# A change to a kernel

A Trainium2 kernel in raw Bass. Each change is traced through the code before it is run; then its result is given, and at the end why.

## The inputs

From the reference program:

~~~python
D_MODEL = 1024
BATCH = 1
SEQ = 512
DEPTH = 1
DEC_BATCH = 8
DEC_SEQ = 4
PAST_LEN = 1024
PAGE_SIZE = 128
EPS = 1e-6
SSD_HEAD_DIM = 64
SSD_INNER = D_MODEL
SSD_HEADS = SSD_INNER // SSD_HEAD_DIM
SSD_GROUPS = 4
SSD_HPG = SSD_HEADS // SSD_GROUPS
SSD_STATE = 128
SSD_CONV = 4
SSD_CHUNK = 128
SSD_CONV_DIM = SSD_INNER + 2 * SSD_GROUPS * SSD_STATE
ATT_HEADS = 8
ATT_HEAD_DIM = 128
ATT_KV_HEADS = 2
ATT_GROUP = ATT_HEADS // ATT_KV_HEADS
IDX_HEADS = 8
IDX_DIM = 64
TOPK_MAX = 256
Q_BLOCK = 128
N_BUCKETS = 32
MAX_DISTANCE = 128
SC_WIDTH = D_MODEL
SC_KERNEL = 3
N_EXPERT_GROUPS = 4
EXPERTS_PER_GROUP = 8
N_EXPERTS = N_EXPERT_GROUPS * EXPERTS_PER_GROUP
EXPERT_FF = 256
TOP_K_EXPERTS = 2
N_IN = sum(IN_SIZES)
kernel_name = "hybrid_ssd_dsa_shortconv_hmoe_step"
F32 = jnp.float32
~~~

The reference program's inputs, by name, type and shape:

~~~text
x_prompt: float32 [1, 512, 1024]
x_sample: float32 [8, 4, 1024]
c_prompt: float32 [1, 1024]
c_sample: float32 [8, 1024]
cache_k: float32 [1, 80, 128, 2, 128]
cache_v: float32 [1, 80, 128, 2, 128]
cache_kidx: float32 [1, 80, 128, 64]
state_ssm: float32 [1, 8, 16, 64, 128]
state_ssm_conv: float32 [1, 8, 3, 2048]
state_sc_conv: float32 [1, 8, 2, 1024]
page_table: int32 [8, 8]
ada_w: float32 [1, 1024, 6144]
ada_b: float32 [1, 6144]
norm1_w: float32 [1, 1024]
norm2_w: float32 [1, 1024]
w_in: float32 [1, 1024, 11352]
ssm_conv_w: float32 [1, 4, 2048]
ssm_conv_b: float32 [1, 2048]
ssm_dt_bias: float32 [1, 16]
ssm_a_log: float32 [1, 16]
ssm_d: float32 [1, 16]
ssm_norm_w: float32 [1, 1024]
sc_conv_w: float32 [1, 3, 1024]
rel_bias: float32 [32, 8]
w_out_ssm: float32 [1, 1024, 1024]
w_out_att: float32 [1, 1024, 1024]
w_out_sc: float32 [1, 1024, 1024]
w_o: float32 [1, 1024, 1024]
router_group_w: float32 [1, 1024, 4]
router_expert_w: float32 [1, 1024, 32]
exp_w_gate: float32 [1, 32, 1024, 256]
exp_w_up: float32 [1, 32, 1024, 256]
exp_w_down: float32 [1, 32, 256, 1024]
final_norm_w: float32 [1024]
~~~

## The kernel

This version passes the check below. Parts that the changes do not touch are left out, as marked.

~~~python
from collections import defaultdict
from contextlib import ExitStack
import numpy as np
import concourse.bass as bass
from concourse import mybir
F32 = mybir.dt.float32
I32 = mybir.dt.int32
U32 = mybir.dt.uint32
ACT = mybir.ActivationFunctionType
ALU = mybir.AluOpType
AX = mybir.AxisListType.X
P = 128
D = 1024
DC = D // P
SEQ = 512
QT = SEQ // P
NB, NS = 8, 4
NEW = NB * NS
NT = SEQ + NEW
HALF = NT // 2
NSEQ = 1 + NB
# ... lines 22 to 50 left out
RING = 8
T_ADA = 0
T_KI = 16
T_QI = T_KI + 1
# ... lines 55 to 72 left out
def shape_constants():
# ... lines 74 to 76 left out
    same = new_b[:, None] == new_b[None, :]
# ... lines 78 to 82 left out
    put("ident", np.eye(P))
    put("ones", np.ones((P, P)))
# ... lines 85 to 114 left out
for _name, _w in (("ada_b", 48), ("norm1", 8), ("norm2", 8), ("final", 8), ("conv_w", XBC * K_SSD),
                  ("conv_b", XBC), ("sc_w", 8 * K_SC), ("dt_bias", H_SSD), ("a_log", H_SSD), ("d_skip", 8),
                  ("ssm_norm", 8), ("rel_bias", H_ATT), ("c", DC * NSEQ), ("router", DC * 36),
# ... lines 118 to 123 left out
        self.eng, self.sem, self.counts = eng, sem, counts
# ... lines 125 to 131 left out
    def at(self, start, *dims, parts=P, base=0):
        n = int(np.prod(dims))
        assert start + n <= self.size, (start, dims, self.size)
        v = self.t[base:base + parts, start:start + n]
        if len(dims) == 2:
            v = v.rearrange("p (a b) -> p a b", b=dims[1])
        if len(dims) == 3:
            v = v.rearrange("p (a b c) -> p a b c", b=dims[1], c=dims[2])
        return v
def build(nc, ins, outs):
    ctx = ExitStack()
    with ctx:
        in_use = []
        def sem(name):
            in_use.append(nc.alloc_semaphore(name=name))
            return in_use[-1]
# ... lines 148 to 155 left out
        A = Arena(ctx.enter_context(nc.sbuf_tensor("arena", [P, size], F32)), size)
# ... lines 157 to 161 left out
        def const(name, parts=P):
            at, w = CONST_AT[name]
            return A.at(a_const + at, w, parts=parts)
# ... lines 165 to 167 left out
        mods = A.at(take(48 * NSEQ), 48, NSEQ)
        gain = A.at(take(2 * DC * NSEQ), 2, DC, NSEQ)
        c_silu = A.at(take(DC * 32), DC, 32)
        eps_col = A.at(take(2), 2)
        small = A.at(take(5 * 24), 5, 24)
        a_ring = take(RING * 1024)
        ring = A.at(a_ring, RING, DC * P)
# ... lines 175 to 177 left out
        xT = A.at(a_x, DC, NT)
# ... lines 179 to 187 left out
        part2 = A.at(a_xb + 4096, 2, HALF)
        wsum2 = A.at(a_xb + 4096 + NT, 2, 4, 512)
        t_h2 = [A.at(a_z + 4 * HALF * i, 4, HALF) for i in range(4)]
# ... lines 191 to 199 left out
        psum = ctx.enter_context(nc.psum_tensor("psum", [P, 8, 512], F32))
        pair = [psum[:, 2 * i:2 * i + 2, 0:HALF] for i in range(4)]
        QUARTERS = tuple((NEW * j, NEW) for j in range(4))
        QUARTER = NT // 4
        def quarters(ap):
            return ap.rearrange("p (q n) -> p q n", q=4)
        def square_sum(pe, sq, c, bank):
            for q in range(4):
                mm = pe.matmul(psum[32 * q:32 * q + 32, bank, 0:QUARTER], lhsT=const("ones")[:, 0:32],
                               rhs=sq[:, c, q * QUARTER:(q + 1) * QUARTER], start=(c == 0), stop=(c == DC - 1))
            return mm
        def spread_quarters(pe, rows, bank):
            for q in range(4):
                lo = 32 * q
                mm = pe.matmul(psum[:, bank + q, 0:QUARTER],
                               lhsT=const("ident")[lo:lo + 32, lo:lo + 1].to_broadcast([32, P]),
                               rhs=rows[lo:lo + 32, :], start=True, stop=True)
            return mm
        def halves(ap):
            return ap.rearrange("p (h n) -> p h n", h=2)
# ... lines 220 to 224 left out
        w_full = [sem(f"w_full{i}") for i in range(RING)]
        w_used = sem("w_used")
        def load_tile(sp, n):
            if n >= RING:
                sp.wait_ge(w_used, n - RING + 1)
            sp.dma_start(ring[:, n % RING, :], ins["weights"][n]).then_inc(w_full[n % RING], 16)
        def load_tiles(sp, a, b):
            b = min(b, T_END)
            while a < b and (a % RING or b - a < RING):
                load_tile(sp, a)
                a += 1
            if a < b:
                with sp.Fori(a // RING, b // RING) as r:
                    for s in range(RING):
                        if a > 0:
                            sp.wait_ge(w_used, r * RING + (s - RING + 1))
                        sp.dma_start(ring[:, s, :], ins["weights"][bass.ds(r * RING + s, 1)].rearrange(
                            "a p n -> (a p) n")).then_inc(w_full[s], 16)
                for n in range(b // RING * RING, b):
                    load_tile(sp, n)
        def tile_ready(pe, n):
            pe.wait_ge(w_full[n % RING], 16 * (n // RING + 1))
        def w_of(n, c, a=0, b=P):
            return ring[:, n % RING, c * P + a:c * P + b]
        def modulation_half(pe, first, bank, c2):
            for j in range(4):
                mm = pe.matmul(psum[32 * j:32 * j + 32, bank, :], lhsT=c_silu[:, 2 * j + c2, :],
                               rhs=ring[:, (first + j) % RING, c2 * 512:c2 * 512 + 512],
                               start=(c2 == 0), stop=(c2 == 1))
            return mm
        def gain_of(dve, link, k, name):
            link(dve.tensor_scalar(gain[:, k], mods[:, 24 * k + 8:24 * k + 16, :], 1.0, None, ALU.add))
            link(dve.tensor_tensor(gain[:, k], gain[:, k],
                                   param(name).unsqueeze(2).to_broadcast([P, DC, NSEQ]), ALU.mult))
        def project(pe, n, out, act):
            for c in range(DC):
                for h in range(2):
                    mm = pe.matmul(out[:, h, :], lhsT=w_of(n, c), rhs=act[:, c, h * HALF:(h + 1) * HALF],
                                   start=(c == 0), stop=(c == DC - 1))
            return mm
        def block_of(act, k, h):
            return act[:, 4 * k:4 * k + 4, h * HALF:(h + 1) * HALF]
# ... lines 267 to 274 left out
        def tile_halves(n):
            return [ring[:, (n + i) % RING, 512 * k:512 * k + 512] for i in range(2) for k in range(2)]
        def weight_sum(dve, n, sums, k, link):
            a11, a12, a21, a22 = tile_halves(n)
            if k == 0:
                for i in (n, n + 1):
                    dve.wait_ge(w_full[i % RING], 16 * (i // RING + 1))
# ... lines 282 to 288 left out
                took(dve.tensor_tensor(c[0], u[0], at, ALU.add))
            elif k == 2:
                took(dve.tensor_tensor(u[0], u[0], at, ALU.add))
            elif k == 3:
                took(dve.tensor_tensor(u[1], u[0], at, ALU.add))
            elif k == 4:
                took(dve.tensor_tensor(c[2], u[1], at, ALU.add))
            elif k == 5:
                dve.tensor_tensor(c[3], u[1], at, ALU.add)
                took(dve.tensor_tensor(u[0], u[0], at, ALU.add))
            else:
                took(dve.tensor_tensor(c[1], u[0], at, ALU.add))
        def blocks_of(two):
            return [two[:, m, h * HALF:(h + 1) * HALF] for m in range(2) for h in range(2)]
        def seven_operands(n, sums, act, t):
            a11, a12, _, a22 = tile_halves(n)
            return ((a11, block_of(act, 0, 0)), (a12, block_of(act, 1, 0)), (sums[:, 1], t[1]), (sums[:, 2], t[2]),
                    (a22, t[3]), (sums[:, 0], t[0]), (sums[:, 3], block_of(act, 1, 1)))
        s_in, s_x, s_csilu, s_modps, s_gain = (sem(n) for n in (
# ... lines 308 to 314 stand in the diff
        near = A.at(a_x + 4 * NT, H_ATT, 2 * P)
        s_eps, s_mrow1 = sem("eps_ready"), sem("modulation_rows1")
        mrow1 = A.at(a_tmp, T_KI * P)
        s_pad = sem("c_silu_padded")
        s_out = sem("out_written")
        outs_written = [0]
        def write(eng, dst, src):
# ... lines 322 to 328 stand in the diff
        s_prod2, s_took2, s_wsum2, s_asum2 = (sem(n) for n in (
            "half_products2", "products_read2", "weight_sums2", "act_sums2"))
        TWO = [(T_QI, qiT[:, 0:2, :]), (T_QI + 2, qiT[:, 2:4, :]), (T_K, kT)] + [
            (T_Q + 2 * j, qT[:, 2 * j:2 * j + 2, :]) for j in range(4)]
        def bank_of_two(w, k):
            return psum[:, (7 * w + k + 3) % 4, 0:HALF]
        s_wisel, s_wi, s_sl, s_srelu, s_sscore, s_scopy = (sem(n) for n in (
            "wi_spread", "wi_ready", "new_index_logits", "new_relu_ready", "new_score_summed", "new_score_out"))
        v_link2 = sem("dve_link2")
        relu_scale = D_IDX ** -0.5 * H_IDX ** -0.5
        page_tab = ctx.enter_context(nc.sbuf_tensor("page_tab", [1, NB * PAGES], I32))
        rb = A.at(a_tmp, 2, 512)
        rs = A.at(a_tmp + 1024, 4, 512)
        a_in = a_tmp + 3264 + 3 * W_SC
        qs = A.at(a_in, NB // 2 * 32)
        wi_rows = A.at(a_in + 128, 2, NEW)
        narrowT = A.at(a_in + 192, NT, parts=24, base=64)
        IDX_UNITS = [(qt, h) for qt in range(1, QT) for h in range(H_IDX)]
        IDX_AT = [6 * (j // 2) + 4 * (j % 2) for j in range(9)]
        s_kiout = sem("index_keys_out")
        s_smps, s_smout, s_kidup = sem("small_turned"), sem("small_out"), sem("index_keys_twice")
        KC = [(0, 512), (512, 512), (1024, NEW)]
        with nc.Block() as block:
# ... lines 352 to 363 stand in the diff
                act.wait_ge(s_par, 16)
                act.activation(c_silu[:, :, 0:NSEQ], param("c").rearrange("p (c n) -> p c n", n=NSEQ),
                               ACT.Silu).then_inc(s_csilu, 1)
                act.wait_ge(s_x, 16)
                for c in range(DC):
# ... lines 369 to 375 stand in the diff
                    act.activation(mrow1[:, g * 512:g * 512 + 512], psum[:, 2 + g, :],
                                   ACT.Copy).then_inc(s_mrow1, 1)
                act.wait_ge(s_gain, 1)
                for c in range(DC):
                    act.wait_ge(s_xn, c + 1)
                    act.activation(hT[:, c, 0:SEQ], sqT[:, c, 0:SEQ], ACT.Identity,
                                   bias=mods[:, c, 0:1], scale=gain[:, 0, c, 0:1]).then_inc(s_h, 1)
            @block.tensor
            def _(pe):
# ... lines 385 to 399 stand in the diff
                    modulation_half(pe, 4 * g, 2 + g, 1).then_inc(w_used, 4)
                for n in range(T_KI):
                    pe.wait_ge(s_mrow1, n // 4 + 1)
                    mm = pe.matmul(psum[:, 7, n * NSEQ:(n + 1) * NSEQ], lhsT=mrow1[:, n * P:n * P + P],
                                   rhs=const("stack")[:, 0:NSEQ], start=True, stop=True)
                mm.then_inc(s_modps, 1)
            @block.vector
            def _(dve):
                link = link_of(dve, v_link1)
# ... lines 409 to 417 stand in the diff
                    param("ada_b")[:, 0:T_KI].unsqueeze(2).to_broadcast([P, T_KI, NSEQ]), ALU.add))
                gain_of(dve, link, 0, "norm1")
                dve.sem_inc(s_gain, 1)
                dve.wait_ge(s_xn, DC)
                for c in range(DC):
                    new = sqT[:, c, SEQ:NT].rearrange("p (b t) -> p b t", t=NS)
                    link(dve.tensor_tensor(new, new, gain[:, 0, c, 1:NSEQ].unsqueeze(2).to_broadcast(
                        [P, NB, NS]), ALU.mult))
                    dve.tensor_tensor(hT[:, c, SEQ:NT].rearrange("p (b t) -> p b t", t=NS), new,
                                      mods[:, c, 1:NSEQ].unsqueeze(2).to_broadcast([P, NB, NS]),
                                      ALU.add).then_inc(s_hs, 1)
            @block.sync
            def _(sp):
                sp.dma_start(page_tab[:], ins["page_table"]).then_inc(s_pt, 16)
                load_tiles(sp, T_KI + RING, T_Q)
                sp.wait_ge(s_ev2, 1)
                write(sp, outs["ki"], kiT[0:D_IDX, :])
                load_tiles(sp, T_Q, T_Z + RING)
                sp.wait_ge(s_took2, 7 * 3)
                write(sp, outs["k"], kT)
                sp.wait_ge(s_ev2, 4)
# ... lines 439 to 454 left out
            def _(pe):
                def two_tiles(w, between=()):
                    n = TWO[w][0]
                    for k, (wv, x) in enumerate(seven_operands(n, wsum2[:, w % 2], hT, t_h2)):
# ... lines 459 to 479 left out
                        else:
                            mm.then_inc(w_used, 2)
# ... lines 482 to 484 left out
                tile_ready(pe, T_KI)
                for c in range(DC):
                    pe.wait_ge(s_h, c + 1)
                    pe.wait_ge(s_hs, c + 1)
                    for h in range(2):
                        mm = pe.matmul(pair[0][:, h, :], lhsT=w_of(T_KI, c), rhs=hT[:, c, h * HALF:(h + 1) * HALF],
                                       start=(c == 0), stop=(c == DC - 1))
                mm.then_inc(w_used, 1)
# ... lines 493 to 497 left out
                for i in range(5):
                    for lo, n in (((0, P),) if i < 4 else QUARTERS):
                        mm = pe.matmul(psum[lo:lo + n, 6, 24 * i:24 * i + 24], lhsT=narrowT[:, P * i:P * i + n],
                                       rhs=const("ident")[64:88, 64:88], start=True, stop=True)
# ... lines 502 to 522 left out
                mm.then_inc(w_used, 2)
                def index_unit(k):
                    qt, h = IDX_UNITS[k]
                    lo, w = 64 * (h % 2), (qt + 1) * P
# ... lines 527 to 536 left out
                    pe.matmul(psum[:, 4 + k % 4, 0:w], lhsT=qiT[lo:lo + 64, h // 2, qt * P:qt * P + P],
                              rhs=kiT[lo:lo + 64, 0:w], start=True, stop=True).then_inc(s_pl, 1)
# ... lines 539 to 541 left out
            def _(act):
                def out(src, dst):
                    return act.activation(dst, src, ACT.Copy)
                act.wait_ge(w_used, T_KI + 1)
                out(pair[0][0:D_IDX], halves(kiT[0:D_IDX, :])).then_inc(s_kiout, 1)
                out(pair[0][64:88], halves(narrowT)).then_inc(s_ev2, 1)
                act.wait_ge(s_kiout, 1)
                act.dma_start(kiT[D_IDX:P, :], kiT[0:D_IDX, :]).then_inc(s_kidup, 16)
                act.wait_ge(s_xn, DC)
# ... lines 551 to 553 left out
                act.dma_start(rel_dram[:, :, 0:REL], rel_sb.unsqueeze(1).to_broadcast([H_ATT, P, REL])).then_inc(
# ... lines 555 to 559 left out
                for u in range(3):
# ... lines 561 to 564 left out
                    else:
                        act.wait_ge(w_used, T_V + 2)
# ... lines 567 to 575 left out
            def _(dve):
# ... lines 577 to 594 left out
                def two_blocks(w, between=()):
                    n, dst = TWO[w]
                    for k in range(7):
                        if k < 6:
                            dve.wait_ge(s_prod2, 6 * w + k + 1)
                        else:
                            dve.wait_ge(w_used, n + 2)
# ... lines 602 to 648 left out
            def seq_new(row, start, seg, lo, hi):
                return row[:, start:start + NB * seg].rearrange("p (b s) -> p b s", s=seg)[:, :, lo:hi]
# ... lines 651 to 667 left out
            def _(sp):
                load_tiles(sp, T_Z + RING, T_Z + RING + 48)
                sp.wait_ge(s_state, XBC)
                sp.dma_start(outs["conv"], conv_state).then_inc(s_convout, 16)
                load_tiles(sp, T_Z + RING + 48, T_SHORT + RING)
# ... lines 673 to 692 left out
            def _(pe):
# ... lines 694 to 699 left out
                def turn(k):
# ... lines 701 to 704 left out
                    for j in range(qt + 1):
                        mm = pe.transpose(psum[:, 5, j * P:j * P + P], sp4[:, k % 3, j * P:j * P + P],
                                          const("ident"))
# ... lines 708 to 718 left out
                def modulation(g):
# ... lines 720 to 726 left out
                    modulation_half(pe, first, 7, 0)
                    mm = modulation_half(pe, first, 7, 1)
                    mm.then_inc(w_used, 4)
                def modulation_turn(g):
                    pe.wait_ge(s_mrow, g + 1)
                    for q in range(4):
                        mm = pe.matmul(psum[:, 7, q * NSEQ:(q + 1) * NSEQ], lhsT=mrow[:, q * P:q * P + P],
                                       rhs=const("stack")[:, 0:NSEQ], start=True, stop=True)
                    mm.then_inc(s_mturn, 1)
                def new_logits(kc):
# ... lines 737 to 743 left out
                    for b4 in range(4 if kc < 2 else 1):
                        for a in range(2):
                            lo, bank = 64 * a, 4 + 2 * (kc > 0) + a
                            if kc < 2:
                                mm = pe.matmul(psum[32 * b4:32 * b4 + 32, bank, 0:w],
                                               lhsT=qs[lo:lo + 64, 32 * b4:32 * b4 + 32],
                                               rhs=kidx[lo:lo + 64, b4, at:at + w], start=True, stop=True)
                            else:
                                mm = pe.matmul(psum[:, bank, 0:w], lhsT=qs[lo:lo + 64, :],
                                               rhs=kiT[lo:lo + 64, SEQ:NT], start=True, stop=True)
# ... lines 754 to 763 left out
                for u in range(N_MAIN):
# ... lines 765 to 783 left out
                    project(pe, main_tile(u), pair[u % 2], hT).then_inc(w_used, 1)
# ... lines 785 to 788 left out
            def _(act):
                rest = SEQ - HALF
                def tile_out(u):
                    src = pair[u % 2]
                    act.wait_ge(w_used, main_tile(u) + 1)
                    if u < 8:
                        act.activation(halves(zT[:, u, :]), src, ACT.Copy).then_inc(s_ev3, 1)
                    elif u < 24:
                        m = u - 8
                        act.activation(xb[:, m, 3:3 + HALF], src[:, 0, :], ACT.Copy)
                        act.activation(xb[:, m, 3 + HALF:3 + SEQ], src[:, 1, 0:rest], ACT.Copy)
                        act.activation(seq_new(xb[:, m, :], SEG_P, SEG_S, 3, 7),
                                       src[:, 1, rest:HALF].rearrange("p (b t) -> p b t", t=NS),
                                       ACT.Copy).then_inc(s_ev3, 1)
                    else:
# ... lines 804 to 806 left out
                        act.activation(halves(tsc[:, m % 2, i, :]), src, ACT.Copy).then_inc(s_ev3, 1)
# ... lines 808 to 820 left out
                for u in range(N_MAIN + 1):
# ... lines 822 to 843 left out
                    if u % 6 == 0 and u:
                        g = u // 6 - 1
                        act.wait_ge(w_used, ada_tile(g) + 4)
# ... lines 847 to 849 left out
                    if 0 <= k < NU:
                        w = (A_UNITS[k][0] + 1) * P
                        act.wait_ge(s_max, k + 1)
                        act.activation(sp4[:, k % 3, 0:w], sp4[:, k % 3, 0:w], ACT.Exp, bias=nmax[:, k:k + 1],
# ... lines 854 to 859 left out
            def _(dve):
# ... lines 861 to 875 left out
                def normalise(k):
# ... lines 877 to 879 left out
                    link(dve.reciprocal(esum[:, k:k + 1], esum[:, k:k + 1]))
# ... lines 881 to 932 left out
                def modulation_out(g):
                    dve.wait_ge(s_mturn, g + 1)
                    at = T_KI + 4 * g
                    dve.tensor_tensor(
                        mods[:, at:at + 4, :], psum[:, 7, 0:4 * NSEQ].rearrange("p (m n) -> p m n", n=NSEQ),
                        param("ada_b")[:, at:at + 4].unsqueeze(2).to_broadcast([P, 4, NSEQ]),
# ... lines 939 to 997 left out
            sg5 = A.at(a_q + 10 * NT, 2, HALF)
# ... lines 999 to 1025 left out
            def _(pe):
                pe.sem_inc(s_kvused, 2)
                def short_half(j):
# ... lines 1029 to 1032 left out
                    for k, bank, act_of in places if j else places[::-1]:
# ... lines 1034 to 1037 left out
                        for c in range(DC):
                            mm = pe.matmul(psum[:, bank, 0:HALF], lhsT=w_of(n, c),
                                           rhs=act_of[:, c, h * HALF:(h + 1) * HALF],
                                           start=(c == 0), stop=(c == DC - 1))
                        mm.then_inc(w_used if h else s_shps, 1)
                short_half(0)
                pe.wait_ge(s_qz, 1)
                for a in range(2):
# ... lines 1046 to 1073 left out
                    for j in range(PAGES):
                        pe.transpose(psum[:, 3 + j // 4, (j % 4) * P:(j % 4) * P + P],
                                     ss5[:, j * P:j * P + P], const("ident"))
                    pe.transpose(psum[0:NEW, 6, 2 * P:3 * P], ss5[:, PAST:KEYS], const("ident")).then_inc(s_st, 1)
# ... lines 1078 to 1095 left out
                    for kv in range(KV):
                        mm = pe.transpose(psum[:, 6, 256 + kv * P:256 + kv * P + P], o5[:, kv * DH:kv * DH + DH],
                                          const("ident"))
                    mm.then_inc(s_ot, 1)
            @block.scalar
            def _(act):
                def sigmoid(j):
                    m = j // 2
                    if j % 2:
                        act.wait_ge(w_used, T_SHORT + j + 1)
# ... lines 1106 to 1109 left out
                    act.activation(sg5[:, j % 2, :], psum[:, 7 if j else 3, 0:HALF], ACT.Sigmoid).then_inc(s_shsig, 1)
                    if j % 2:
                        load_tile(act, T_SHORT + RING + j - 1)
                        load_tile(act, T_SHORT + RING + j)
# ... lines 1114 to 1118 left out
                for a in range(2):
# ... lines 1120 to 1122 left out
                    act.activation(ss5, ss5, ACT.Exp, bias=st5[:, 2 * a:2 * a + 1],
# ... lines 1124 to 1145 left out
            def _(dve):
                link = link_of(dve, v_link5)
                dve.wait_ge(s_nearl, 16 * 4)
                def gated(j):
# ... lines 1150 to 1153 left out
                    dve.tensor_tensor(short5[:, m % 2, h * HALF:(h + 1) * HALF], sg5[:, h, :],
                                      psum[:, 5, 0:HALF], ALU.mult).then_inc(s_short, 1)
                for a in range(2):
# ... lines 1157 to 1165 left out
                    link(dve.tensor_tensor(
                        ss5[:, PAST:KEYS].rearrange("p (b t) -> p b t", t=NS),
                        flat[:, PAST:KEYS].rearrange("p (b t) -> p b t", t=NS),
                        snear[:, P:P + NS].unsqueeze(1).to_broadcast([P, NB, NS]), ALU.add))
# ... lines 1170 to 1172 left out
                    link(dve.reciprocal(st5[:, 2 * a + 1:2 * a + 2], st5[:, 2 * a + 1:2 * a + 2]))
# ... lines 1174 to 1176 left out
        retire([*w_full, w_used, s_out, *s_shout])
# ... lines 1178 to 1206 left out
        s_xn = sem("new_compact")
# ... lines 1208 to 1231 left out
        def decays_of(a, gp, j):
            return dec7[:, 8 * gp:8 * gp + 8, 4 * a + j].unsqueeze(2).to_broadcast([P, 8, P_SSD])
# ... lines 1234 to 1250 left out
        t_z = [A.at(a_wg + 4096 + 4 * HALF * i, 4, HALF) for i in range(4)]
        t_h = [A.at(a_x + 4 * HALF * i, 4, HALF) for i in range(4)]
        part8 = A.at(a_s6 + 2656, 2, HALF)
        sgw = A.at(a_xb + 8 * W_XB, 2, NT)
        tmw = A.at(a_s6 + 1024, 2, NT)
        assert a_wg + 4096 + 16 * HALF <= size
# ... lines 1257 to 1262 left out
        def pairs_of(e):
            k = 0 if e < 3 else 2 * (e % 2)
            return pair[k], pair[k + 1]
        with nc.Block() as block:
            @block.gpsimd
            def _(pool):
# ... lines 1269 to 1271 left out
                last.then_inc(s_xn, 1)
                pool.tensor_copy(shift_new.rearrange("p c (b t) -> p c b t", t=NS),
                                 mods[:, 24:32, 1:NSEQ].unsqueeze(3).to_broadcast([P, DC, NB, NS])).then_inc(s_shn, 1)
            @block.sync
            def _(sp):
                sp.dma_start(states, ins["state"].rearrange("n (b d) -> n b d", b=NB)).then_inc(s_st6, 16)
                load_tiles(sp, T_MERGE + RING, T_MERGE + 2 * RING)
# ... lines 1279 to 1281 left out
            def _(act):
# ... lines 1283 to 1286 left out
                act.activation(sp_e, sp_e, ACT.Ln, bias=1.0).then_inc(s_e6, 1)
# ... lines 1288 to 1292 left out
                def early_out(k):
                    act.wait_ge(s_early, k + 1)
                    act.activation(early[:, k // 2, (k % 2) * HALF:(k % 2 + 1) * HALF],
                                   psum[:, (2, 7)[k % 2], 0:HALF], ACT.Copy).then_inc(s_earlyout, 1)
# ... lines 1297 to 1313 left out
            def _(pe):
                def early_half(k):
# ... lines 1316 to 1319 left out
                    for c in range(DC):
                        mm = pe.matmul(psum[:, (2, 7)[k % 2], 0:HALF], lhsT=w_of(n, c),
                                       rhs=act_of[:, c, (k % 2) * HALF:(k % 2 + 1) * HALF],
                                       start=(c == 0), stop=(c == DC - 1))
                    mm.then_inc(s_early, 1)
                    if k % 2:
                        pe.wait_ge(s_early, k + 1)
                        pe.sem_inc(w_used, 1)
                early_half(0)
                pe.wait_ge(s_dt, 1)
                for i in range(5):
                    m = P if i < 4 else NEW
                    for k, (whole, new) in enumerate((("upto", "upto_new"), ("after", "after_new"))):
                        lhsT = const(whole) if i < 4 else const(new, NEW)
                        at = 80 * k + H_SSD * i
                        for lo, n in (((0, P),) if i < 4 else QUARTERS):
                            mm = pe.matmul(psum[lo:lo + n, 3, at:at + H_SSD], lhsT=lhsT, rhs=adt[0:m, i, :],
                                           start=True, stop=True)
                mm.then_inc(s_small6, 1)
                def turn(i):
# ... lines 1340 to 1342 left out
                    for m in range(8):
                        mm = pe.transpose(psum[:, m // 4, (m % 4) * P:(m % 4) * P + P],
                                          xb[:, m, i * P:i * P + P], const("ident"))
                    mm.then_inc(s_t6, 1)
                def turn_b(i):
                    pe.wait_ge(s_xdt, i + 1)
                    for m in range(4):
                        mm = pe.transpose(psum[:, 0, m * P:m * P + P], xb[:, 8 + m, i * P:i * P + P],
                                          const("ident"))
                    mm.then_inc(s_t6b, 1)
                def decays(k):
# ... lines 1354 to 1362 left out
                    for j in range(HPG):
                        h = HPG * g + j
                        mm = pe.matmul(psum[:, 4 + k % 2, j * P:j * P + P],
                                       lhsT=adt[:, i, h:h + 1].to_broadcast([P, P]), rhs=const("upto"),
                                       start=True, stop=True)
                    mm.then_inc(s_csb, 1)
                def ys(k):
# ... lines 1370 to 1374 left out
                    for j in range(HPG):
                        h = HPG * g + j
                        lo = 64 * (h % 2)
                        out = psum[lo:lo + 64, 6, (j // 2) * P:(j // 2) * P + P]
# ... lines 1379 to 1385 left out
                def new_turns():
                    pe.wait_ge(s_xn, 1)
# ... lines 1388 to 1390 left out
                    for m in range(12):
                        for lo, n in QUARTERS:
                            mm = pe.matmul(psum[lo:lo + n, m // 4, (m % 4) * P:(m % 4) * P + P], lhsT=xn[:, m, :],
                                           rhs=const("ident"), start=True, stop=True)
# ... lines 1395 to 1400 left out
                    for h in range(H_SSD):
                        mm = pe.matmul(psum[:, 4, h * NEW:h * NEW + NEW],
                                       lhsT=adt[0:NEW, 4, h:h + 1].to_broadcast([NEW, P]),
# ... lines 1404 to 1420 left out
            def _(dve):
                link = link_of(dve, v_link6)
                link(dve.tensor_tensor(dt5, small[:, :, 0:H_SSD],
                                       param("dt_bias").unsqueeze(1).to_broadcast([P, 5, H_SSD]), ALU.add))
# ... lines 1425 to 1429 left out
                dve.scalar_tensor_tensor(adt, dt5, -1.0, a_neg.unsqueeze(1).to_broadcast([P, 5, H_SSD]),
# ... lines 1431 to 1434 left out
                def pre(k):
                    i, g = C_UNITS[k]
                    if g == 0:
# ... lines 1438 to 1443 left out
                        link(dve.tensor_tensor(
                            heads(xdt), psum[:, 0:2, :].rearrange("p a (h n) -> p (a h) n", n=P_SSD),
                            dt5[:, i, :].unsqueeze(2).to_broadcast([P, H_SSD, P_SSD]), ALU.mult))
                        dve.tensor_tensor(heads(xdtd), heads(xdt),
                                          dte[:, i, :].unsqueeze(2).to_broadcast([P, H_SSD, P_SSD]),
# ... lines 1449 to 1453 left out
                    link(dve.tensor_tensor(
                        e, psum[:, 4 + k % 2, :].rearrange("p (j n) -> p j n", n=P),
                        cs5[:, i, HPG * g:HPG * g + HPG].unsqueeze(2).to_broadcast([P, HPG, P]),
# ... lines 1457 to 1459 left out
                def mid(k):
# ... lines 1461 to 1465 left out
                    dve.tensor_tensor(ch, ch, xb[:, 12 + g, i * P:i * P + P].unsqueeze(1).to_broadcast(
                        [P, HPG, P]), ALU.mult)
                    dve.tensor_tensor(e, e, (cbm, cbm2)[k % 2].unsqueeze(1).to_broadcast([P, HPG, P]),
                                      ALU.mult).then_inc(s_mid, 1)
                def spread_new():
                    dve.wait_ge(s_cm0, 1)
                    dve.wait_ge(s_xn, 1)
# ... lines 1473 to 1477 left out
                def post(k):
# ... lines 1479 to 1486 left out
                    if i:
                        link(dve.tensor_tensor(heads(st), heads(st), ecl[:, k % 2, :].unsqueeze(2).to_broadcast(
# ... lines 1489 to 1502 left out
            def _(pool):
                pool.wait_ge(s_csb, NCU)
                pool.wait_ge(s_xn, 1)
# ... lines 1506 to 1513 left out
            def _(pe):
# ... lines 1515 to 1532 left out
                for h in range(H_SSD):
                    lo = 64 * (h % 2)
                    mm = pe.matmul(psum[lo:lo + 64, 6, (h // 2) * NEW:(h // 2) * NEW + NEW],
# ... lines 1536 to 1538 left out
                def shift_logits():
                    for c in range(DC):
                        pe.matmul(psum[:, 0, 0:36], lhsT=mods[:, 24 + c, 0:1].to_broadcast([P, P]),
# ... lines 1542 to 1583 left out
            def _(dve):
# ... lines 1585 to 1588 left out
                link(dve.tensor_tensor(e3, psum[0:NEW, 4, :].rearrange("p (h n) -> p h n", n=NEW),
                                       cs5[0:NEW, 4, :].unsqueeze(2).to_broadcast([NEW, H_SSD, NEW]),
                                       ALU.subtract))
                dve.tensor_scalar(e7, e7, 0.0, None, ALU.min).then_inc(s_c7, 1)
                dve.tensor_tensor(cb7, psum[0:NEW, 3, 0:G_SSD * NEW].rearrange("p (g n) -> p g n", n=NEW),
                                  const("upto_new", NEW).unsqueeze(1).to_broadcast([NEW, G_SSD, NEW]), ALU.mult)
                bc = lambda a: a[:, 4, :].unsqueeze(2).to_broadcast([P, H_SSD, P_SSD])
# ... lines 1596 to 1598 left out
                for g in range(G_SSD):
                    at = g * HPG * NEW
                    e_g = e7[:, at:at + HPG * NEW].rearrange("p (j n) -> p j n", n=NEW)
                    last = dve.tensor_tensor(e_g, e_g, cb7[:, g, :].unsqueeze(1).to_broadcast(
# ... lines 1603 to 1606 left out
                link(dve.tensor_tensor(yn, xn[:, 0:8, :], param("d_skip").unsqueeze(2).to_broadcast(
# ... lines 1608 to 1632 left out
            def _(sp):
# ... lines 1634 to 1636 left out
                load_tiles(sp, T_MERGE + 2 * RING, T_END)
            @block.scalar
            def _(act):
                def sigmoid(e):
                    act.wait_ge(w_used, T_MERGE + 2 * (EARLY + e) + 2)
                    if e >= 2:
                        act.wait_ge(s_pd, e - 1)
                    act.activation(halves(sg8[:, e % 2, :]), pairs_of(e)[1], ACT.Sigmoid).then_inc(s_sig, 1)
# ... lines 1645 to 1651 left out
                for e in range(2):
                    sigmoid(e)
                    for g in (2 * e, 2 * e + 1):
# ... lines 1655 to 1657 left out
                        act.activation(halves(rs8[:, g % 2, :]), pair[2 + g % 2], ACT.Sqrt,
                                       bias=eps_col[:, 0:1], scale=1.0 / 256).then_inc(s_std8, 1)
# ... lines 1660 to 1665 left out
            def _(pe):
                pe.wait_ge(s_sud, 12)
                for e in range(LATE):
# ... lines 1669 to 1672 left out
                    for k, (out, act_of) in enumerate(zip(pairs_of(e), (A.at(a_q, 8, NT), hT))):
# ... lines 1674 to 1676 left out
                        project(pe, u + k, out, act_of).then_inc(w_used, 1)
                    if e < 2:
                        for g in (2 * e, 2 * e + 1):
# ... lines 1680 to 1683 left out
                            for m in (2 * g, 2 * g + 1):
                                pe.wait_ge(s_sq8, m + 1)
                                for h in range(2):
                                    mm = pe.matmul(pair[2 + g % 2][:, h, :], lhsT=const("ones"),
                                                   rhs=sq8[:, m, h * HALF:(h + 1) * HALF],
                                                   start=(m % 2 == 0), stop=(m % 2 == 1))
                            mm.then_inc(s_ss8, 1)
                for w in range(N_SEVEN):
                    n = T_SEVEN + 2 * w
                    act_of, t = ((hT, t_h), (zT, t_z))[w % 2]
                    for k, (wv, x) in enumerate(seven_operands(n, wsum[:, w % 2], act_of, t)):
# ... lines 1695 to 1715 left out
                        mm = half_product(pe, psum[:, (7 * w + k) % 8, 0:HALF], wv, x)
                        if k < 6:
                            mm.then_inc(s_prod, 1)
                    mm.then_inc(w_used, 2)
            @block.vector
            def _(dve):
                link = link_of(dve, v_link8)
                sum_link, act_link, took = link_of(dve, s_wsum), link_of(dve, s_asum), link_of(dve, s_took)
                def seven_blocks(w, dst):
# ... lines 1725 to 1728 left out
                    for k in range(7):
                        if k < 6:
                            dve.wait_ge(s_prod, 6 * w + k + 1)
                        else:
                            dve.wait_ge(w_used, n + 2)
# ... lines 1734 to 1855 left out
        both = A.at(a_r + 1040, NR, NE)
# ... lines 1857 to 1872 left out
        with nc.Block() as block:
            @block.sync
            def _(sp):
                sp.dma_start(xT, ins["x"]).then_inc(s_x10, 16)
            @block.tensor
            def _(pe):
                pe.sem_inc(s_gu, 2)
                pe.sem_inc(s_dn, 2)
                for u in range(8):
# ... lines 1882 to 1884 left out
                    project(pe, T_O + u, pair[u % 4], merged).then_inc(w_used, 1)
            @block.vector
            def _(dve):
# ... lines 1888 to 1891 left out
                for m in range(8):
                    ps, gate = pair[m % 4], mods[:, 16 + m, :]
                    dve.wait_ge(w_used, T_O + m + 1)
# ... lines 1895 to 1902 left out
                dve.tensor_tensor(xn11.rearrange("p c (b t) -> p c b t", t=NS),
                                  xT[:, :, SEQ:NT].rearrange("p c (b t) -> p c b t", t=NS),
                                  gain[:, 1, :, 1:NSEQ].unsqueeze(3).to_broadcast([P, DC, NB, NS]),
                                  ALU.mult).then_inc(s_xn, 1)
            @block.scalar
            def _(act):
                act.activation(std11[:, 0:1], eps_col[:, 0:1], ACT.Sqrt)
                for c in range(DC):
# ... lines 1911 to 1913 left out
                    act.activation(sq11[:, c % 4, :], xT[:, c, :], ACT.Square).then_inc(s_sq11, 1)
# ... lines 1915 to 1918 left out
                for out, src in ((std11, psum[:, 1, 0:P]), (std_new, psum[:, 2, 0:NEW])):
                    act.activation(out, src, ACT.Sqrt, bias=eps_col[:, 0:1], scale=1.0 / D).then_inc(s_std11, 1)
# ... lines 1921 to 1945 left out
            def _(pe):
# ... lines 1947 to 1967 left out
                pe.wait_ge(s_xn, 1)
# ... lines 1969 to 1974 left out
                pe.transpose(psum[0:NEW, 2, 2 * P:2 * P + NEW], std_new[0:NEW, :],
                             const("ident")[0:NEW, 0:NEW]).then_inc(s_rstd11, 1)
                pe.wait_ge(s_lgt, 3)
                for i in range(NR):
                    lo = 64 * (i // 2) if i < 4 else 0
                    src = lgT[lo:lo + 36, i % 2 * P:i % 2 * P + P] if i < 4 else lgT_new
                    at = (i % 2 if i < 4 else 2) * 36
                    pe.transpose(psum[0:src.shape[1], 7 if lo else 6, at:at + 36], src,
                                 const("ident")[lo:lo + 36, lo:lo + 36]).then_inc(s_rt, 1)
# ... lines 1984 to 2010 left out
            def _(dve):
# ... lines 2012 to 2023 left out
                dve.reciprocal(std_new, std_new).then_inc(s_rnew, 1)
# ... lines 2025 to 2093 left out
            def _(sp):
# ... lines 2095 to 2103 left out
                with sp.Fori(0, trips) as r:
# ... lines 2105 to 2107 left out
                    sp.wait_ge(w_used, T_END)
# ... lines 2109 to 2232 left out
            def _(dve):
# ... lines 2234 to 2249 left out
                def x_out(r, p):
                    dve.wait_ge(s_xps, r * NP + (p + 3))
                    dve.tensor_tensor(xgT[:, p % 2, :].rearrange("p (c n) -> p c n", n=P),
                                      psum[:, 0:2, :].rearrange("p a (c n) -> p (a c) n", n=P),
                                      mods[:, 24:32, 0:1].to_broadcast([P, DC, P]), ALU.add).then_inc(s_xsb, 1)
# ... lines 2255 to 2337 left out
            def _(pe):
# ... lines 2339 to 2354 left out
                spread_quarters(pe, rq13, 2).then_inc(s_rs13, 1)
            @block.scalar
            def _(act):
                act.wait_ge(s_scattered, 1)
                act.activation(rq13[:, 0:1], eps_col[:, 0:1], ACT.Sqrt)
                for c in range(DC):
                    act.wait_ge(s_yres, c + 1)
                    act.activation(sq13[:, c, 0:256], xT[:, c, 0:256], ACT.Square).then_inc(s_sq13, 1)
                for c in range(DC):
                    act.wait_ge(s_yres, DC + 1 + c + 1)
                    act.activation(sq13[:, c, 256:NT], xT[:, c, 256:NT], ACT.Square).then_inc(s_sq13, 1)
# ... lines 2366 to 2375 left out
            def _(dve):
# ... lines 2377 to 2398 left out
                dve.tensor_tensor(xT[:, :, SEQ:NT], xT[:, :, SEQ:NT], tmp13, ALU.add).then_inc(s_yres, 1)
                residual(1)
                dve.wait_ge(s_std13, 1)
                dve.reciprocal(rq13, rq13).then_inc(s_r13, 1)
# ... lines 2403 to 2500 left out
~~~

## The check

Each version is built for the chip and then run in the instruction-level simulator with its race detector on. The run must end, and the outputs must be finite and agree with the reference within bounds. A version can fail by a data race, a semaphore race, a deadlock, NaN or inf, wrong values, a read of memory that it has not written, or a refusal by the build. The simulator fills memory that was never written with NaN and refuses most reads of bytes that still belong to an earlier tile. The race detector takes semaphore waits and drains, with what follows from them, as order. Queue order serves between TensorE's matmuls and transposes, except in the row-tile case below; on another engine it does not order a compute instruction's write after an earlier compute instruction's read, whatever the distance. It also counts as data races, when nothing orders them, two engines on one PSUM bank and 32-partition quadrant, reads included; two matmuls from different row tiles of one tiling mode into one bank and quadrant; and two Pool instructions in which different Q7 cores both read or both write the same 16 partitions, the cores being counted from each operand's start partition. A wait on an engine's compute instruction covers its earlier compute instructions. Most reads of SBUF or PSUM bytes last written under another tensor's name are refused, padding included.

## Change 1, to the kernel above

~~~diff
--- before.py
+++ after.py
@@ -308,7 +308,7 @@
             "in_loaded", "x_loaded", "c_silu_ready", "mods_in_psum", "gain_ready"))
         s_sq, s_ss, s_std, s_xn, s_h, s_hs, v_link1 = (sem(n) for n in (
             "squares_ready", "square_sums", "std_ready", "x_normed", "h_prompt", "h_sample", "dve_link1"))
-        s_par = sem("params_loaded")
+        s_par, s_rstd1, s_rs1 = sem("params_loaded"), sem("rstd_ready1"), sem("rstd_spread1")
         s_rel, s_relout, s_reld, s_near = (sem(n) for n in (
             "rel_in_psum", "rel_in_sbuf", "rel_in_dram", "near_loaded"))
         rel_sb = A.at(a_x, REL, parts=H_ATT)
@@ -322,7 +322,7 @@
             eng.dma_start(dst, src).then_inc(s_out, 16)
             outs_written[0] += 16
         a_sq, a_rstd = a_q, a_q + DC * NT
-        sqT, rstd = A.at(a_sq, DC, NT), A.at(a_rstd, NT)
+        sqT, rstd = A.at(a_sq, DC, NT), A.at(a_rstd, QUARTER)
         s_pt, s_kidx, s_ev2, s_relu, s_acc, s_pl, s_qs = (sem(n) for n in (
             "page_table_loaded", "kidx_loaded", "att_tile_out", "relu_ready", "relu_used", "index_logits",
             "qs_ready"))
@@ -352,12 +352,12 @@
             @block.sync
             def _(sp):
                 sp.dma_start(A.at(a_param, PARAM_W), ins["params"]).then_inc(s_par, 16)
-                for n in range(3):
+                for n in range(4):
                     load_tile(sp, n)
                 sp.dma_start(A.at(a_const, CONST_W), ins["consts"]).then_inc(s_in, 16)
+                for n in range(4, RING):
+                    load_tile(sp, n)
                 sp.dma_start(xT, ins["x"]).then_inc(s_x, 16)
-                for n in range(3, RING):
-                    load_tile(sp, n)
                 load_tiles(sp, RING, T_KI + RING)
             @block.scalar
             def _(act):
@@ -369,7 +369,7 @@
                     act.activation(sqT[:, c, :], xT[:, c, :], ACT.Square).then_inc(s_sq, 1)
                 act.wait_ge(s_ss, 1)
                 act.wait_ge(s_eps, 1)
-                act.activation(halves(rstd), pair[0], ACT.Sqrt, bias=eps_col[:, 0:1],
+                act.activation(rstd, psum[:, 0, 0:QUARTER], ACT.Sqrt, bias=eps_col[:, 0:1],
                                scale=1.0 / D).then_inc(s_std, 1)
                 for g in range(4):
                     act.wait_ge(w_used, 4 * g + 4)
@@ -385,15 +385,19 @@
                 pe.wait_ge(s_csilu, 1)
                 pe.wait_ge(s_pad, 1)
                 for g in range(4):
-                    if g == 2:
+                    if g == 3:
                         pe.wait_ge(s_in, 16)
                         for c in range(DC):
                             pe.wait_ge(s_sq, c + 1)
-                            for h in range(2):
-                                mm = pe.matmul(pair[0][:, h, :], lhsT=const("ones"),
-                                               rhs=sqT[:, c, h * HALF:(h + 1) * HALF],
-                                               start=(c == 0), stop=(c == DC - 1))
+                            mm = square_sum(pe, sqT, c, 0)
                         mm.then_inc(s_ss, 1)
+                        pe.wait_ge(s_rstd1, 1)
+                        for q in range(4):
+                            lo = 32 * q
+                            mm = pe.matmul(psum[:, q // 2, q % 2 * QUARTER:q % 2 * QUARTER + QUARTER],
+                                           lhsT=const("ident")[lo:lo + 32, lo:lo + 1].to_broadcast([32, P]),
+                                           rhs=rstd[lo:lo + 32, :], start=True, stop=True)
+                        mm.then_inc(s_rs1, 1)
                     for j in range(4):
                         tile_ready(pe, 4 * g + j)
                     modulation_half(pe, 4 * g, 2 + g, 0)
@@ -409,9 +413,10 @@
                 dve.memset(c_silu[:, :, NSEQ:32], 0.0).then_inc(s_pad, 1)
                 dve.memset(eps_col, EPS).then_inc(s_eps, 1)
                 dve.wait_ge(s_std, 1)
-                link(dve.reciprocal(rstd, rstd))
+                dve.reciprocal(rstd, rstd).then_inc(s_rstd1, 1)
+                dve.wait_ge(s_rs1, 1)
                 for c in range(DC):
-                    dve.tensor_tensor(sqT[:, c, :], xT[:, c, :], rstd, ALU.mult).then_inc(s_xn, 1)
+                    dve.tensor_tensor(halves(sqT[:, c, :]), halves(xT[:, c, :]), pair[0], ALU.mult).then_inc(s_xn, 1)
                 dve.wait_ge(s_modps, 1)
                 link(dve.tensor_tensor(
                     mods[:, 0:T_KI, :], psum[:, 7, 0:T_KI * NSEQ].rearrange("p (m n) -> p m n", n=NSEQ),
~~~

### Trace

1. The hunks, in order.
- Hunk 1: two new semaphores, `s_rstd1` and `s_rs1`.
- Hunk 2: `rstd` shrinks from `NT` columns to `QUARTER`. NT = 512 + 32 = 544, HALF = 272, QUARTER = 136.
- Hunk 3: SP issue order. Tiles 0..3, then consts (`s_in`), tiles 4..7, then `xT` (`s_x`).
- Hunk 4: the Sqrt reads `psum[:, 0, 0:136]` in place of `pair[0]` and writes `rstd` as [128, 136].
- Hunk 5: the TensorE block moves from g == 2 to g == 3. It uses `square_sum` into bank 0, a wait on `s_rstd1`, four spreading matmuls into banks 0 and 1, and an increment of `s_rs1`.
- Hunk 6: the reciprocal increments `s_rstd1` in place of `link`. VectorE waits on `s_rs1` and multiplies by `pair[0]` from PSUM.

2. Hunk 3. Do the reordered loads block anything? `load_tile` waits only `if n >= RING`, so tiles 0..7 and `xT` issue without a wait. Each DMA keeps its own semaphore: `w_full[n % RING]`, `s_in`, `s_x`. Readers wait on the full 16: `act.wait_ge(s_x, 16)`, `pe.wait_ge(s_in, 16)`, `tile_ready`. Completion order between these DMAs is therefore not relied on.

3. A cycle of waits? TensorE at g = 3 waits on `s_sq` (ScalarE), then on `s_rstd1` (VectorE).
- ScalarE issues Silu, 8 Squares, `wait_ge(s_ss, 1)` and the Sqrt, and only then `wait_ge(w_used, 4 * g + 4)`. The Sqrt needs nothing from group 3.
- VectorE issues two memsets, `wait_ge(s_std, 1)`, the reciprocal (`s_rstd1` = 1), then `wait_ge(s_rs1, 1)`.
- TensorE passes `s_rstd1`, spreads, sets `s_rs1` = 1, then runs group 3 and brings `w_used` to 16.
- SP: tile 8 needs `w_used` ≥ 1 and tile 15 needs ≥ 8. Groups 0 and 1 give 8 before g = 3. `xT` is issued ahead of those waits.
The chain is `s_x` → `s_sq` → `s_ss` → `s_std` → `s_rstd1` → `s_rs1`, and each link is met. Each new semaphore has one increment and one wait for 1, so no other increment can meet it.

4. `square_sum` into bank 0. For c = 0..7 and q = 0..3 the output is `psum[32q:32q+32, 0, 0:136]`, `lhsT` is `ones[:, 0:32]` over 128 partitions, and `rhs` is `sq[:, c, 136q:136q+136]`. The last trip reads columns 408:544 of chunk 7, inside NT.
- Do the four open groups clear each other's bits? The Trainium skill, "PSUM — Partial Sum Buffer", states that a `first_mm` clears the bank only on the quadrants it writes, and that groups in different quadrants of one bank are independent. Each q has its own quadrant and its own `start=(c == 0)`.
- All operands start at partition 0, so these are column tiles of one row position.
- `const("ones")` is covered by `s_in`, and chunk c by `pe.wait_ge(s_sq, c + 1)`.
- `s_ss` rides on the last matmul (c = 7, q = 3), and a wait on it covers the earlier ones.

5. The Sqrt. It reads bank 0, columns 0:136, all four quadrants. Step 4 wrote every one of those elements. TensorE meanwhile stands at `pe.wait_ge(s_rstd1, 1)`, which follows from the Sqrt through `s_std` and the reciprocal, so no matmul touches bank 0 during the read. Banks 2..4 of groups 0..2 are other banks. `rstd` is fully written as [128, 136]; quadrant q holds tokens 136q..136q+135.

6. The dropped `link`. It ordered the reciprocal before VectorE's own read of `rstd`. VectorE no longer reads `rstd`. TensorE does, after `s_rstd1`. The multiplies overwrite `sqT`, last read by `square_sum`; `dve.wait_ge(s_rs1, 1)` is on a later TensorE instruction and covers those reads. That write-after-read is ordered.

7. The spreading matmuls, by hand:
- q = 0: operands on partitions 0:32, output `psum[:, 0, 0:136]`
- q = 1: operands on partitions 32:64, output `psum[:, 0, 136:272]`
- q = 2: operands on partitions 64:96, output `psum[:, 1, 0:136]`
- q = 3: operands on partitions 96:128, output `psum[:, 1, 136:272]`

Values first. `ident[lo:lo+32, lo:lo+1]` broadcast to [32, 128] selects row `lo`, so every output partition receives quarter q. Bank 0 columns 0:272 hold tokens 0..271, and bank 1 holds tokens 272..543. This matches `pair[0]` = `psum[:, 0:2, 0:HALF]` against `halves(...)`. Does `start=True` at q = 1 harm q = 0's result? It clears bits and not data, and nothing accumulates afterwards. The layout is right. Operands are fp32 in SBUF, with starts at 0/32/64/96.

8. Are q = 0 and q = 1 ordered in bank 0? The Trainium skill, "TensorE: Matmul & The Clock Gate", takes the row tile from where `lhsT` and `rhs` start in SBUF, and states that K = 32 matmuls at different row groups run concurrently. Here q = 0 is row tile 0 and q = 1 is row tile 32, both K = 32, M = 128: one tiling mode.
- Both write bank `q // 2` = 0 on all 128 partitions, so they share all four quadrants.
- Between them stands no wait and no drain: the loop body is the matmul alone, and `mm.then_inc(s_rs1, 1)` comes after the loop.
- Do the disjoint columns 0:136 and 136:272 separate them? The Trainium skill, "PSUM — Partial Sum Buffer", states that a different address in the same bank and quadrant still collides, and that two TensorE writes from different row tiles of one tiling mode into one bank and quadrant raise the error.
- The check grants queue order between TensorE instructions except across row tiles, and names this pair as a data race.
- The helper `spread_quarters` writes `psum[:, bank + q, 0:QUARTER]`, one bank per row tile; the new loop packs two row tiles per bank.

Nothing printed orders q = 0 with q = 1. The same holds for q = 2 (row tile 64) and q = 3 (row tile 96) in bank 1. The pair is unordered on every schedule.

9. Remaining places.
- The multiply takes one PSUM input, `pair[0]`, and one SBUF input, all shaped [128, 2, 272], which is legal for VectorE.
- During it TensorE writes bank 5 (group 3) and bank 7, and ScalarE reads banks 2..5. None is bank 0 or 1.
- The next printed write to `pair[0]` is in the following block, behind `pe.wait_ge(s_h, c + 1)` and `pe.wait_ge(s_hs, c + 1)`. The `s_hs` increments follow `dve.wait_ge(s_xn, DC)`, which covers all eight reads.
- The allocation of two more semaphores goes through `sem`; the total cannot be formed, as lines are left out.

10. Weighing. Waits, shapes, values and cross-engine PSUM order close in steps 2 to 7 and 9. One fault remains: the matmul of q = 1 writes bank 0 from row tile 32 directly after q = 0 wrote it from row tile 0, with no wait between. It is reached once `s_rstd1` is met, before any later result is formed. The forecast is that the race detector stops the run there with a PSUM bank conflict.

Verdict before the run: it fails with a data race (chance of passing: 4 in 100).

### Result

The version failed with a data race.

~~~text
PsumBankConflict: PSUM bank conflict (core 0): PE WRITE(psum) and the earlier PE WRITE(psum) both use PSUM bank 0, partitions 0-31, and nothing orders them: the earlier instruction is PE instruction #57 and engine PE is only synchronized with PE instructions through #56. PSUM collision: two Tensor Engine matmuls from different row tiles (stationary operands at SBUF partitions 0 and 32, tiling mode 32x128) write the same PSUM bank quadrant (partitions 0-127 and 0-127) without ordering. The PE array runs different row tiles of one tiling mode concurrently; on trn2 this is NRT error 1004 (PSUM_COLLISION) at 4 or more fp32 columns per matmul and silently wrong sums at 1-2 columns.
Prior Instruction I-271 :  PE Matmult wait:S[rstd_ready1]>=1 out=[dt.float32@psum_set:[[4096, 128], [1, 136]]] in=[dt.float32@arena_set+25110:[[53120, 32], [1, 136]], dt.float32@arena_set:[[53120, 32], [0, 128]]] start_tensor_calc=True stop_tensor_calc=True tile_size=(32, 128) tile_position=(0, 0) 
Current Instruction I-272 :  PE Matmult out=[dt.float32@psum_set+136:[[4096, 128], [1, 136]]] in=[dt.float32@arena_set+1724950:[[53120, 32], [1, 136]], dt.float32@arena_set+1699872:[[53120, 32], [0, 128]]] start_tensor_calc=True stop_tensor_calc=True tile_size=(32, 128) tile_position=(32, 0) 
~~~

## Trying a fix

Step 8 found this fault: I-271 is q = 0 (row tile 0, columns 0:136), I-272 is q = 1 (row tile 32, offset 136), both in bank 0. A repair can order q = 1 after q = 0, and q = 3 after q = 2. Four separate banks would break the `pair[0]` layout.

~~~diff
--- before.py
+++ after.py
@@ -395,8 +395,9 @@
                         for q in range(4):
                             lo = 32 * q
-                            mm = pe.matmul(psum[:, q // 2, q % 2 * QUARTER:q % 2 * QUARTER + QUARTER],
-                                           lhsT=const("ident")[lo:lo + 32, lo:lo + 1].to_broadcast([32, P]),
-                                           rhs=rstd[lo:lo + 32, :], start=True, stop=True)
-                        mm.then_inc(s_rs1, 1)
+                            if q % 2:
+                                pe.wait_ge(s_rs1, q)
+                            pe.matmul(psum[:, q // 2, q % 2 * QUARTER:q % 2 * QUARTER + QUARTER],
+                                      lhsT=const("ident")[lo:lo + 32, lo:lo + 1].to_broadcast([32, P]),
+                                      rhs=rstd[lo:lo + 32, :], start=True, stop=True).then_inc(s_rs1, 1)
                     for j in range(4):
                         tile_ready(pe, 4 * g + j)
@@ -415,5 +416,5 @@
                 dve.wait_ge(s_std, 1)
                 dve.reciprocal(rstd, rstd).then_inc(s_rstd1, 1)
-                dve.wait_ge(s_rs1, 1)
+                dve.wait_ge(s_rs1, 4)
                 for c in range(DC):
                     dve.tensor_tensor(halves(sqT[:, c, :]), halves(xT[:, c, :]), pair[0], ALU.mult).then_inc(s_xn, 1)
~~~

Each of the four matmuls now adds 1 to `s_rs1`. The waits for 1 and 3 count every increment issued so far, so q = 1 follows q = 0 and q = 3 follows q = 2; q = 1 and q = 2 use different banks. VectorE waits for all 4. No wait needs a later increment, so no deadlock arises. The remaining risk is a fault that the early stop hid, likely in lines left out; the printed order and values close. Chance of passing: 88 in 100.

The patched version passed the check.

The patched version passed, so ordering the two pairs is enough for the simulator; it was not run on a chip. The patch cures the fault and keeps the `pair[0]` layout. It gives up part of the overlap of the spreading matmuls, since only q = 1 and q = 2 may still overlap: besides the two needed pairs, the waits also put q = 2 after q = 0 and q = 3 after q = 1, which use different banks. The second pair's wait was not tested alone.

## Why change 1 failed

The deciding rule: matmuls from different row tiles of one tiling mode run concurrently and may not write one bank and quadrant unordered, even at disjoint columns. It comes from the check and from the Trainium skill, "PSUM — Partial Sum Buffer". That page gives error 1004 from 4 fp32 columns per matmul; these write 136, so a chip would be harmed too. Before the change no spreading stood here: `rstd` came at full width from K = 128 matmuls of one row position.

The trace in hindsight. Step 8 decided it. Its second pair, q = 2 and q = 3 in bank 1, was not reached in the first run, since the detector stopped before it; in the patched version the wait for 3 orders that pair. Step 3's count of one increment and one wait for 1 holds for change 1; in the patched version `s_rs1` has four increments, two waits on TensorE and one for 4 on VectorE. Step 6 rested on `link_of`, whose definition is left out, and step 9 on the next printed write to `pair[0]`, with lines left out before it; the passing run showed no fault at either. The semaphore total that step 9 left open is settled: the build accepted both new semaphores.

To carry over. When a change lets matmuls from different row tiles write the same PSUM bank, list each matmul's operand start partition, tiling mode, bank and quadrants. Writes from two row tiles of one tiling mode to one bank and quadrant need a wait or an explicit drain between them, or separate banks or quadrants; disjoint columns and queue order do not serve.
